# A change to a kernel

A Trainium2 kernel in Tile. Each change is traced through the code before it is run; then its result is given, and at the end why.

## The inputs

From the reference program:

~~~python
D_MODEL = 1024
BATCH = 1
SEQ = 512
DEPTH = 1
H_A = 8
DK_A = 64
DV_A = 64
W_A = H_A * DV_A
CONV_K = 4
CHUNK = 64
H_B = 8
DH_B = 64
W_B = H_B * DH_B
HI = 8
DI = 64
TOPK_MAX = 256
Q_BLOCK = 128
ROT_DIM = DH_B // 4
ROPE_THETA = 500000.0
D_FF = 2816
PLE_DIM = 256
EPS = 1e-6
MIX_SIZES = (W_A, W_A, W_A, W_A, H_A, H_A,
             W_B, W_B, W_B, HI * DI, DI, HI,
             D_MODEL, D_MODEL)
MIX_COLS = sum(MIX_SIZES)
kernel_name = "hybrid_gdn_dsa_macaron_layer"
_drawn_inputs = setup_inputs
def setup_inputs(seed: int = 0) -> dict:
    key = jax.random.key(seed)
    ks = iter(jax.random.split(key, 40))
    f32 = jnp.float32
    L, D = DEPTH, D_MODEL
    def nrm(shape, fan_in):
        return jax.random.normal(next(ks), shape, f32) * (fan_in ** -0.5)
    def gain(shape):
        return 1.0 + 0.02 * jax.random.normal(next(ks), shape, f32)
    x = jax.random.normal(next(ks), (BATCH, SEQ, D), f32)
    p = jax.random.normal(next(ks), (DEPTH, BATCH, SEQ, PLE_DIM), f32)
    a_log = jnp.log(jax.random.uniform(next(ks), (L, H_A), f32, 1.0, 16.0))
    dt = jnp.exp(jax.random.uniform(next(ks), (L, H_A), f32, math.log(0.001), math.log(0.1)))
    dt_bias = dt + jnp.log(-jnp.expm1(-dt))
    return {
        "x": x,
        "p": p,
        "ffn1_norm_pre": gain((L, D)),
        "ffn1_norm_post": gain((L, D)),
        "ffn1_w_in": nrm((L, D, 2 * D_FF), D),
        "ffn1_w_out": nrm((L, D_FF, D), D_FF),
        "mix_norm_pre": gain((L, D)),
        "mix_norm_post": gain((L, D)),
        "mix_w_in": nrm((L, D, MIX_COLS), D),
        "conv_w": nrm((L, CONV_K, 3 * W_A), CONV_K),
        "a_log": a_log,
        "dt_bias": dt_bias,
        "dn_norm_g": gain((L, DV_A)),
        "idx_k_norm_g": gain((L, DI)),
        "w_br_a": nrm((L, W_A, D), W_A),
        "w_br_b": nrm((L, W_B, D), W_B),
        "mix_w_out": nrm((L, D, D), D),
        "ffn2_norm_pre": gain((L, D)),
        "ffn2_norm_post": gain((L, D)),
        "ffn2_w_in": nrm((L, D, 2 * D_FF), D),
        "ffn2_w_out": nrm((L, D_FF, D), D_FF),
        "ple_norm_pre": gain((L, D)),
        "ple_norm_post": gain((L, D)),
        "ple_w_gate": nrm((L, D, D), D),
        "ple_w_proj": nrm((L, PLE_DIM, D), PLE_DIM),
    }
def setup_inputs(seed=0):
    import zlib
    import numpy as np
    out = dict(_drawn_inputs(seed))
    spreads = {}
    factors = {'ffn1_norm_post': 3.006,
     'mix_norm_post': 4.682,
     'dn_norm_g': 16.342,
     'idx_k_norm_g': 30.776,
     'ffn2_norm_pre': 22.813,
     'ffn2_norm_post': 35.961,
     'ple_norm_pre': 32.154,
     'ple_norm_post': 23.688}
    for name, (base, spread) in spreads.items():
        noise = np.random.default_rng([zlib.crc32(name.encode()), seed]).standard_normal(out[name].shape)
        drawn = base * np.exp(spread * noise) if base else spread * noise
        out[name] = __import__('jax').numpy.asarray(drawn.astype(out[name].dtype))
    for name, factor in factors.items():
        out[name] = (out[name] * factor).astype(out[name].dtype)
    return out
~~~

## The kernel

This version passes the check below. Parts that the changes do not touch are left out, as marked.

~~~python
from contextlib import ExitStack
import concourse.bass as bass
import concourse.tile as tile
from concourse import mybir
from concourse._compat import with_exitstack
F32 = mybir.dt.float32
F32R = mybir.dt.float32r
AF = mybir.ActivationFunctionType
ALU = mybir.AluOpType
AX = mybir.AxisListType
PSUM = bass.MemoryType.PSUM
DRAM = bass.MemoryType.DRAM
T = 512
D = 1024
KT = 8
FT = 22
EPS = 1e-6
BIG = 1e30
FILL = -3.3e38
TAKEN = -3.4e38
C_ID, C_G, C_TRI, C_CB, C_COS, C_SIN = 0, 128, 136, 264, 392, 424
C_N = 456
P_CONV, P_ALOG, P_DT, P_DN, P_IK = 0, 48, 56, 64, 128
P_N = 192
G_F1, G_MIX, G_F2, G_PLE = 0, 2, 4, 6
@with_exitstack
def layer_kernel(ctx, tc, x, pT, wf1, wo1, wfm, wsm, wtm, wbr, wout, wf2, wo2, wgate, wproj,
                 gains, consts, params, out, dbg=None):
    nc = tc.nc
    V, A, G, PE, SY = nc.vector, nc.scalar, nc.gpsimd, nc.tensor, nc.sync
    cp = ctx.enter_context(tc.tile_pool(name="cp", bufs=1))
    wp = ctx.enter_context(tc.tile_pool(name="wp", bufs=3))
    up = ctx.enter_context(tc.tile_pool(name="up", bufs=1))
    sp = ctx.enter_context(tc.tile_pool(name="sp", bufs=2))
    hp = ctx.enter_context(tc.tile_pool(name="hp", bufs=1))
    dp = ctx.enter_context(tc.tile_pool(name="dp", bufs=1, space=DRAM))
    pp_ = ctx.enter_context(tc.tile_pool(name="psum", bufs=4, space=PSUM))
    class Env:
        pass
    env = Env()
    def pool(name, side="left"):
        return tc.tile_pool(name=name, bufs=1, reuse_waits="tile", side=side)
    def mmp(name="mm"):
        return pp_.tile([128, 512], F32, name=name, tag="mm")
    def axp(name="ax"):
        return pp_.tile([128, 512], F32, name=name, tag="ax")
    def dump(name, ap):
        if dbg is not None and name in dbg:
            SY.dma_start(dbg[name], ap)
    cst = cp.tile([128, C_N], F32, name="cst")
    prm = cp.tile([128, P_N], F32, name="prm")
# ... lines 52 to 56 left out
    ones = cp.tile([128, 128], F32, name="ones")
    V.memset(ones, 1.0)
    mhalf = cp.tile([128, 32], F32, name="mhalf")
    V.memset(mhalf, -0.5)
    def rsqrt(out_, in_, n, inner=None):
        e = mhalf[:, :n]
        if inner:
            e = e.rearrange("p (a b) -> p a b", b=inner)
        G.tensor_tensor(out_, in_, e, op=ALU.pow)
    def gain_row(i):
        return bass.AP(tensor=gains.tensor, offset=gains.offset + i * D, ap=[[0, 128], [1, D]])
    def wchunk(src, n=1024, dst=None):
        raw = wp.tile([128, 1024], F32, name="raw", tag="raw", bufs=2)
        SY.dma_start(raw[:, :n], src)
        if dst is None:
            hi = wp.tile([128, 1024], F32R, name="whi", tag="whi", bufs=3)
            lo = wp.tile([128, 1024], F32R, name="wlo", tag="wlo", bufs=3)
        else:
            hi, lo = dst
        A.copy(hi[:, :n], raw[:, :n])
        V.tensor_sub(lo[:, :n], raw[:, :n], hi[:, :n].bitcast(F32))
        return hi, lo
    def mm3(ps, l, r, start, stop):
        PE.matmul(ps, l[0], r[0], start=start, stop=False)
        PE.matmul(ps, l[0], r[1], start=False, stop=False)
        PE.matmul(ps, l[1], r[0], start=False, stop=stop)
    def cols(pair, a, b):
        return pair[0][:, a:b], pair[1][:, a:b]
    def tr(dst, src, n=128):
        PE.transpose(dst, src, ident[:n, :n])
    SEG = (slice(0, 256), slice(256, 512))
    ALL = slice(0, T)
    def new_u():
        return (up.tile([128, KT, T], F32R, name="uhi"), up.tile([128, KT, T], F32R, name="ulo"))
    def u_at(u, k, n):
        return u[0][:, k, n], u[1][:, k, n]
    def inv_rms(ss, half):
        ms = sp.tile([128, 1], F32, name="ms", bufs=4)
        f = 4.0 if half else 1.0
        V.tensor_scalar(ms, ss, f / D, f * EPS, op0=ALU.mult, op1=ALU.add)
        r = sp.tile([128, 1], F32, name="rinv", bufs=4)
        rsqrt(r, ms, 1)
        return r
    def first_u(tt, h, u, t):
        hs = sp.tile([128, 1], F32, name="hs", bufs=4)
# ... lines 102 to 104 left out
        for j in range(2):
            pt = axp("put")
            for i in range(4):
                k = 4 * j + i
                tr(pt[:, i * 128:(i + 1) * 128], t[:, k * 128:(k + 1) * 128])
            for i in range(4):
                k = 4 * j + i
# ... lines 112 to 116 left out
    def make_u(tt, h, gn, u, t):
        hs = sp.tile([128, 1], F32, name="hs", bufs=4)
# ... lines 119 to 122 left out
        for j in range(2):
            pt = axp("put")
            for i in range(4):
                k = 4 * j + i
                tr(pt[:, i * 128:(i + 1) * 128], t[:, k * 128:(k + 1) * 128])
            pv = pt.rearrange("p (a b) -> p a b", b=128)
            ks = slice(4 * j, 4 * j + 4)
            A.copy(u[0][:, ks, tk], pv)
            V.tensor_sub(u[1][:, ks, tk], pv, u[0][:, ks, tk].bitcast(F32))
    def out_proj(nj, load, lhs, order1, order2, held, half, ys, gp, finish, evac=None, lead=0, held0=0):
        sums = [sp.tile([128, 2], F32, name=f"sums{tt}", bufs=1) for tt in range(4)]
        junk = env.tail.tile([128, T], F32, name="junk")
        def part(ps, tt, w, j, start, stop):
            tk = slice(tt * 128, tt * 128 + 128)
            for i in range(2):
                mm3(ps, lhs(2 * j + i, tk), cols(w, i * 512, i * 512 + 512), start and i == 0, stop and i == 1)
        def done(tt, ch, ps):
            c = slice(ch * 512, ch * 512 + 512)
            src = ps
            if evac is not None:
                src = evac(tt, c, ps)
            A.activation(junk, src, AF.Square, accum_out=sums[tt][:, ch:ch + 1])
            V.tensor_tensor(ys[tt][:, c], src, gp[:, c], op=ALU.mult)
        def close(tt):
            ss = sp.tile([128, 1], F32, name="ss", bufs=4)
            V.tensor_tensor(ss, sums[tt][:, 0:1], sums[tt][:, 1:2], op=ALU.add)
            finish(tt, inv_rms(ss, half))
        for ch, order in ((0, order1), (1, order2)):
# ... lines 151 to 170 left out
    def start_tiles(tiles, u):
        for si, n in enumerate(SEG):
            for i, (w, r, ev) in enumerate(tiles):
                ps = (mmp if si == 0 else axp)("p0")
                for k in range(KT):
                    mm3(ps[:r, n], cols(w, k * r, (k + 1) * r), u_at(u, k, n), k == 0, k == KT - 1)
                ev(n, ps)
    def sandwich_tail(h, ys, gn, u):
        def finish(tt, r):
            V.scalar_tensor_tensor(h[:, tt, :], ys[tt], r, h[:, tt, :], op0=ALU.mult, op1=ALU.add)
            make_u(tt, h, gn, u, ys[tt])
        return finish
    def start_weights(fp, wf, n, slots):
        for i in range(n):
            dst = None
            if i >= slots:
                c = 14 + 2 * (i - slots)
                dst = (fp.tile([128, 1024], F32R, name=f"xh{i}", tag=f"hid{c}"),
                       fp.tile([128, 1024], F32R, name=f"xl{i}", tag=f"hid{c + 1}"))
            yield wchunk(wf[i], dst=dst)
    def ffn(fp, wf, wo, h, u, gi, gn_i, first):
        env.tail = fp
        hid = [None] * FT
        g = {}
        def ev(f, part):
            def run(n, ps):
                if part == 0:
                    if f == 2 and len(first) == 6:
                        t = g[f] = fp.tile([128, T], F32, name="gt", tag="gt")
                    else:
                        t = g[f] = sp.tile([128, T], F32, name="gt", tag="t512", bufs=2)
                    A.activation(t[:, n], ps[:, n], AF.Silu)
                else:
                    t = g[f]
                    V.tensor_tensor(t[:, n], ps[:, n], t[:, n], op=ALU.mult)
                    A.copy(hid[f][:, 0, n], t[:, n])
                    V.tensor_sub(hid[f][:, 1, n], t[:, n], hid[f][:, 0, n].bitcast(F32))
            return run
        def hid_tile(f):
            return fp.tile([128, 2, T], F32R, name=f"hid{f}")
# ... lines 211 to 222 left out
        gp = fp.tile([128, D], F32, name="gp")
        gn = fp.tile([128, D], F32, name="gn")
        A.dma_start(gp, gain_row(gi))
        A.dma_start(gn, gain_row(gn_i))
        ys = [fp.tile([128, D], F32, name=f"ys{tt}") for tt in range(4)]
        u2 = new_u()
        def load(ch, j, a):
            dst = None
            if a is not None:
                dst = [fp.tile([128, 1024], F32R, name=f"xo{a}{i}", tag=f"hid{14 + 2 * a + i}") for i in range(2)]
            return wchunk(wo[ch, j], dst=dst)
# ... lines 234 to 237 left out
    hdram = dp.tile([128, 4, D], F32, name="hdram")
    gd = dp.tile([16, 128, T], F32, name="gd")
    ybd = dp.tile([128, KT, T], F32, name="ybd")
    dgd = dp.tile([4, 32, 32, 32], F32, name="dgd")
    zd = dp.tile([4, 32, 32, 32], F32, name="zd")
    rowd = dp.tile([2, 4, 8, 128], F32, name="rowd")
    h = hp.tile([128, 4, D], F32, name="h", tag="hz")
    with pool("f1") as fp:
        xt = [fp.tile([128, D], F32, name=f"ys{i}") for i in range(2)]
# ... lines 247 to 249 left out
        gn = fp.tile([128, D], F32, name="gn")
# ... lines 251 to 269 left out
    with pool("mx") as mx:
        mix_pool = ExitStack()
        mp = mix_pool.enter_context(pool("mixp"))
        sm = mp.tile([128, 4, 88], F32, name="sm")
        def fm_mm(ps, w):
            for k in range(KT):
                mm3(ps, cols(w, k * 128, (k + 1) * 128), u_at(u, k, ALL), k == 0, k == KT - 1)
        def conv_mm(j):
            w = wchunk(wfm[j])
            ps = mmp("pc")
            fm_mm(ps, w)
            y = sp.tile([128, T], F32, name="cy", tag="t512", bufs=2)
            cw = prm[:, P_CONV + 4 * j:P_CONV + 4 * j + 4]
            A.activation(y, ps, AF.Copy, scale=cw[:, 3:4])
            for i in (2, 1, 0):
                d = 3 - i
                V.scalar_tensor_tensor(y[:, d:], ps[:, :T - d], cw[:, i:i + 1], y[:, d:], op0=ALU.mult, op1=ALU.add)
            if j < 8:
                dst = (qT, kT)[j // 4][:, j % 4, :]
            else:
                dst = mx.tile([128, T], F32, name="vfm", tag="gst", bufs=3)
            A.activation(dst, y, AF.Silu)
            return dst
        def conv_tr(j, dst):
            pr = j % 4
            pt = axp("pct")
            for c in range(4):
                tr(pt[:, c * 128:c * 128 + 128], dst[:, c * 128:c * 128 + 128])
            pt = pt.rearrange("p (c h d) -> p c h d", h=2, d=64)
            hs = slice(2 * pr, 2 * pr + 2)
            def by_head(a):
                return a[:, :, hs][:, :, :, None].to_broadcast([128, 4, 2, 64])
            def tok(a):
                return a[:, :, pr * 128:pr * 128 + 128].rearrange("p c (h d) -> p c h d", d=64)
            if j < 8:
                sq = mx.tile([128, T], F32, name="sq", tag="grl", bufs=2).rearrange("p (c h d) -> p c h d", h=2, d=64)
                A.activation(sq, pt, AF.Square)
                V.tensor_reduce((ssq, ssk)[j // 4][:, :, hs], sq, axis=AX.X, op=ALU.add)
            if j >= 8:
                V.tensor_tensor(tok(vbt), pt, by_head(rkb), op=ALU.mult)
            elif j >= 4:
                V.tensor_tensor(tok(kd), pt, by_head(ex[:, 2]), op=ALU.mult)
        def gate_ev(j):
            t = mx.tile([128, T], F32, name="gst", bufs=3)
            def run(n, ps):
                A.activation(t[:, n], ps[:, n], AF.Tanh, scale=0.5)
                if n.stop == T:
                    SY.dma_start(gd[j], t)
            return run
        def gate_tile(j):
            w = wchunk(wfm[12 + j])
            pg = mmp("pg")
            fm_mm(pg, w)
            gate_ev(j)(ALL, pg)
        def gate_load(j):
            t = mx.tile([128, T], F32, name="grl", bufs=2)
            SY.dma_start(t, gd[j])
            return t
        def tm_mm(ps, tt, w):
            for k in range(KT):
                c = (k % 4) * 256
                mm3(ps, u_at(u, k, slice(tt * 128, tt * 128 + 128)), cols(w[k // 4], c, c + 256), k == 0, k == KT - 1)
        def tm_group(g, evac, after=None):
            for ch in range(2):
                w = [wchunk(wtm[4 * g + 2 * ch + i]) for i in range(2)]
                for tt in range(4):
                    ps = mmp("ptm")
                    tm_mm(ps[:, :256], tt, w)
                    evac(tt, slice(ch * 256, ch * 256 + 256), ps[:, :256])
                    if after is not None:
                        after()
        sx = [(mp if t in ("kT", "kd", "qT") else mx).tile([128, 2, 1024], F32R, name=f"sx{t}", tag=t)
              for t in ("kT", "kd", "qT", "oa", "ol")]
        sx = [(t[:, 0], t[:, 1]) for t in sx]
        smT = sp.tile([128, T], F32, name="smT", tag="t512", bufs=2)
        xqi = mp.tile([128, 4, T], F32, name="xqi", tag="vbt")
# ... lines 346 to 352 left out
        for si, n in enumerate(SEG):
            psum = (mmp if si == 0 else axp)
            def gate(j):
                ps = psum("p0")
                for k in range(KT):
                    mm3(ps[:, n], cols(w_g[j], k * 128, (k + 1) * 128), u_at(u, k, n), k == 0, k == KT - 1)
                gev[j](n, ps)
            def small():
                ps = psum("p0")
                for k in range(KT):
                    mm3(ps[:88, n], cols(w_s, k * 88, (k + 1) * 88), u_at(u, k, n), k == 0, k == KT - 1)
                A.copy(smT[:88, n], ps[:88, n])
            if si == 1:
                small()
# ... lines 367 to 383 left out
        qT = mp.tile([128, 4, T], F32, name="qT", tag="qT")
        pst = axp("psmt")
        for tt in range(4):
            tr(pst[:, tt * 88:(tt + 1) * 88], smT[:88, tt * 128:(tt + 1) * 128], 88)
        A.copy(sm, pst[:, 0:352].rearrange("p (t c) -> p t c", c=88))
        dump("sm", sm)
        def rope(x, hd):
            xv = x.rearrange("p t (h d) -> p t h d", d=64)
            a, b = xv[:, :, :, 0:8], xv[:, :, :, 8:16]
            cb = cos[:, :, None, :].to_broadcast([128, 4, hd, 8])
            sb = sin[:, :, None, :].to_broadcast([128, 4, hd, 8])
            t = [ap.tile([128, 4, hd, 8], F32, name=f"rp{i}", tag=f"rp{i}_{hd}", bufs=1) for i in range(4)]
            V.tensor_tensor(t[0], a, cb, op=ALU.mult)
            V.tensor_tensor(t[1], b, sb, op=ALU.mult)
            V.tensor_tensor(t[2], b, cb, op=ALU.mult)
            V.tensor_tensor(t[3], a, sb, op=ALU.mult)
            V.tensor_tensor(a, t[0], t[1], op=ALU.subtract)
            V.tensor_tensor(b, t[2], t[3], op=ALU.add)
        hz = hp.tile([128, 2, 4, T], F32, name="hz")
        qbT, kbT = hz[:, 0], hz[:, 1]
        ki = ap.tile([128, 4, 128], F32, name="ki")
        kiT = [ap.tile([128, T], F32R, name=f"kiT{i}") for i in range(2)]
        wq = ap.tile([128, 4, 8], F32, name="wq")
        V.tensor_scalar(wq, sm[:, :, 80:88], 8.0 ** -0.5, None, op0=ALU.mult)
        ks = sm[:, :, 16:80]
        ksq = ap.tile([128, 4, 64], F32, name="ksq", bufs=1)
        A.activation(ksq, ks, AF.Square)
        kss = sp.tile([128, 4], F32, name="kss", bufs=1)
        V.tensor_reduce(kss, ksq, axis=AX.X, op=ALU.add)
        V.tensor_scalar(kss, kss, 1.0 / 64, EPS, op0=ALU.mult, op1=ALU.add)
        rki = sp.tile([128, 4], F32, name="rki", bufs=1)
        rsqrt(rki, kss, 4)
        V.tensor_tensor(ki[:, :, 0:64], ks, rki[:, :, None].to_broadcast([128, 4, 64]), op=ALU.mult)
        V.tensor_tensor(ki[:, :, 0:64], ki[:, :, 0:64],
# ... lines 418 to 420 left out
        def tm_to_fm(src, dst):
            for pr in range(4):
                pt = axp("ptr")
                for tt in range(4):
                    tr(pt[:, tt * 128:(tt + 1) * 128], src[:, tt, pr * 128:(pr + 1) * 128])
                A.copy(dst[:, pr, :], pt)
        def group_rope(g, f, tag, dst, after=None):
            x = ap.tile([128, 4, T], F32, name=f"tm{g}", tag=tag)
            tm_group(g, lambda tt, c, ps: A.activation(x[:, tt, c], ps, AF.Copy, scale=f), after)
            rope(x, 8)
            tm_to_fm(x, dst)
        qiT = [mp.tile([128, 4, T], F32R, name=f"qi{i}", tag=t) for i, t in enumerate(("kT", "kd"))]
        qiT = [qiT[hd // 4][:, hd % 4, :] for hd in range(8)]
        rope(xqi, 8)
        for pr in range(4):
            pt = axp("pqi")
            for tt in range(4):
                tr(pt[:, tt * 128:(tt + 1) * 128], xqi[:, tt, pr * 128:(pr + 1) * 128])
            for i in range(2):
                q = qiT[2 * pr + i]
                own, other = slice(64 * i, 64 * i + 64), slice(64 - 64 * i, 128 - 64 * i)
                A.copy(q[own], pt[own])
                V.tensor_sub(q[other], pt[own], q[own].bitcast(F32))
        pki = axp("pki")
        for tt in range(4):
            tr(pki[:, tt * 128:(tt + 1) * 128], ki[:, tt, :])
        A.copy(kiT[0], pki)
        V.tensor_sub(kiT[1], pki, kiT[0].bitcast(F32))
        works = {}
        for tt in (3, 2, 1):
            S = 128 * (tt + 1)
            sc = tp.tile([128, S], F32, name=f"sc{tt}")
            for hd in range(8):
                pd = axp("pd")
                for i in range(2):
                    PE.matmul(pd[:, :S], qiT[hd][:, tt * 128:(tt + 1) * 128], kiT[i][:, :S], start=i == 0, stop=i == 1)
                rl = tp.tile([128, T], F32, name="rl", tag="at", bufs=3)
# ... lines 458 to 460 left out
                else:
                    V.scalar_tensor_tensor(sc, rl[:, :S], wq[:, tt, hd:hd + 1], sc,
                                           op0=ALU.mult, op1=ALU.add)
            G.affine_select(sc[:, S - 128:S], sc[:, S - 128:S], pattern=[[-1, 128]],
                            compare_op=ALU.is_ge, fill=FILL, base=0, channel_multiplier=1)
# ... lines 466 to 469 left out
        def drip(n):
            for _ in range(min(n, len(rounds))):
                tt, r = rounds.pop(0)
                sc = works[tt]
                m8 = sp.tile([128, 8], F32, name="m8", bufs=3)
                V.max(m8, sc)
                V.match_replace(sc, m8, sc, TAKEN)
                if r == 15:
                    V.tensor_scalar(sc, sc, TAKEN, BIG, op0=ALU.not_equal, op1=ALU.mult)
        def g32(name):
            return mp.tile([128, 4, 8], F32, name=name)
        def bc64(ap_):
            return ap_[:, :, None].to_broadcast([128, 8, 64])
        def v64(ap_):
            return ap_.rearrange("p (h d) -> p h d", d=64)
        xa, ax_, e, s_, s2, acc, g_, beta = [g32(n) for n in ("xa", "axx", "ee", "ss", "s2", "sacc", "gg", "beta")]
        V.tensor_tensor(xa, sm[:, :, 0:8], prm[:, None, P_DT:P_DT + 8].to_broadcast([128, 4, 8]), op=ALU.add)
        V.scalar_tensor_tensor(ax_, xa, -1.0, xa, op0=ALU.mult, op1=ALU.min)
        A.activation(e, ax_, AF.Exp)
        V.tensor_scalar(s_, e, 2.0, None, op0=ALU.add)
        V.reciprocal(s_, s_)
        V.tensor_tensor(s_, s_, e, op=ALU.mult)
        V.tensor_tensor(s2, s_, s_, op=ALU.mult)
        V.tensor_scalar(acc, s2, 1.0 / 17, 1.0 / 15, op0=ALU.mult, op1=ALU.add)
        for d in (13, 11, 9, 7, 5, 3, 1):
            V.tensor_tensor(acc, acc, s2, op=ALU.mult)
            V.tensor_scalar(acc, acc, 1.0 / d, None, op0=ALU.add)
        V.scalar_tensor_tensor(acc, acc, 2.0, s_, op0=ALU.mult, op1=ALU.mult)
        V.scalar_tensor_tensor(acc, xa, 0.0, acc, op0=ALU.max, op1=ALU.add)
        eal = mp.tile([128, 8], F32, name="eal")
        A.activation(eal, prm[:, P_ALOG:P_ALOG + 8], AF.Exp)
        V.scalar_tensor_tensor(g_, acc, -1.0, eal[:, None, :].to_broadcast([128, 4, 8]),
                               op0=ALU.mult, op1=ALU.mult)
        A.activation(beta, sm[:, :, 8:16], AF.Exp, scale=-1.0)
        V.tensor_scalar(beta, beta, 1.0, None, op0=ALU.add)
        V.reciprocal(beta, beta)
        pgc = axp("pgc")
        PE.matmul(pgc[:, 0:32], tri, g_.rearrange("p a b -> p (a b)"), start=True, stop=True)
        PE.matmul(pgc[:, 32:64], ones, g_.rearrange("p a b -> p (a b)"), start=True, stop=True)
        gcs = mp.tile([128, 3, 4, 8], F32, name="gcs")
        A.copy(gcs[:, 0], pgc[:, 0:32].rearrange("p (a b) -> p a b", b=8))
        A.copy(gcs[:, 1], pgc[:, 32:64].rearrange("p (a b) -> p a b", b=8))
        V.tensor_tensor(gcs[:, 2], gcs[:, 1], gcs[:, 0], op=ALU.subtract)
        ex = mp.tile([128, 3, 4, 8], F32, name="ex")
        A.activation(ex, gcs, AF.Exp)
        ngc = g32("ngc")
        V.tensor_scalar(ngc, gcs[:, 0], -1.0, None, op0=ALU.mult)
        dump("gg", g_)
        group_rope(1, -0.125, "tmC", qbT, lambda: drip(1))
        group_rope(2, 1.0, "tmA", kbT, lambda: drip(1))
        vb = tp.tile([128, 4, T], F32, name="vb")
        tm_group(3, lambda tt, c, ps: A.activation(vb[:, tt, c], ps, AF.Copy), lambda: drip(1))
        dsa_pool.close()
        for j in [11,12]:
            gate_tile(j)
            drip(4)
        kT = mp.tile([128, 4, T], F32, name="kT")
        kd = mp.tile([128, 4, T], F32, name="kd")
        ssq, ssk, rq, rk, s8, s82, rkb, sbt = [g32(n) for n in ("ssq", "ssk", "rq", "rk", "s8", "s82", "rkb", "sbt")]
        rows = mp.tile([128, 2, 4, 8], F32, name="rows")
        vbt = mp.tile([128, 4, T], F32, name="vbt")
        gp = gdn_pool.enter_context(pool("gdn"))
        BT = gp.tile([128, 32, 128], F32, name="BT")
        KQs = gp.tile([128, 32, 128], F32, name="KQs")
        def chunk_blocks():
            for c in range(4):
                tk = slice(c * 128, c * 128 + 128)
                us = slice(8 * c, 8 * c + 8)
                kbr = mx.tile([128, 4, 128], F32, name="kbr", tag="grl", bufs=2)
                for hh in range(2):
                    SY.dma_start(kbr[64 * hh:64 * hh + 64], rowd[1, c, hh::2][None].to_broadcast([64, 4, 128]))
                V.tensor_tensor(kbr, kT[:, :, tk], kbr, op=ALU.mult)
                for h4 in range(2):
                    DT = tp.tile([128, 4, 128], F32, name="DT", tag="at", bufs=3)
                    SY.dma_start(DT, rowd[0, c, 4 * h4:4 * h4 + 4][None].to_broadcast([128, 4, 128]))
                    G.affine_select(DT, DT, pattern=[[0, 4], [1, 128]], compare_op=ALU.is_ge, fill=-BIG,
                                    base=0, channel_multiplier=-1)
                    V.tensor_tensor(DT, DT, gcs[:, 0, c, 4 * h4:4 * h4 + 4][:, :, None].to_broadcast([128, 4, 128]),
                                    op=ALU.subtract)
                    A.activation(DT, DT, AF.Exp)
                    pA = [mmp("pA") for _ in range(2)]
                    for i2 in range(2):
                        pr = 2 * h4 + i2
                        for hh in range(2):
                            hb = slice(64 * hh, 64 * hh + 64)
                            PE.matmul(pA[hh][:, i2 * 128:i2 * 128 + 128], kT[hb, pr, tk], kbr[hb, pr, :],
                                      start=True, stop=True)
                            PE.matmul(pA[hh][:, 256 + i2 * 128:384 + i2 * 128], kT[hb, pr, tk], qT[hb, pr, tk],
                                      start=True, stop=True)
                    for hh in range(2):
                        u0 = 8 * c + 4 * h4 + hh
                        d2 = DT[:, hh::2, :]
                        for dst, o in ((BT, 0), (KQs, 256)):
                            V.tensor_tensor(dst[:, u0:u0 + 3:2, :], pA[hh][:, o:o + 256].rearrange("p (a b) -> p a b", b=128),
                                            d2, op=ALU.mult)
                    yield
                for b in range(4):
                    bs = slice(32 * b, 32 * b + 32)
                    SY.dma_start(dgd[b, us].rearrange("u j i -> j u i"), BT[bs, us, bs])
        blocks = chunk_blocks()
        ztmp = gp.tile([128, 256], F32, name="ztmp")
        late = []
        for j in list(range(4, 8)) + list(range(4)) + list(range(8, 12)):
            drip(1)
            late.append((j, conv_mm(j)))
            if j != 4:
                conv_tr(*late.pop(0))
            if j == 0:
                V.tensor_scalar(ssk, ssk, EPS, None, op0=ALU.add)
                rsqrt(rk, ssk, 32, 8)
            if j == 2:
                tc.keep_in_program_order(V.tensor_tensor(rkb, rk, beta, op=ALU.mult))
                V.tensor_copy(rows[:, 0], gcs[:, 0])
                V.tensor_tensor(rows[:, 1], rkb, rk, op=ALU.mult)
                V.scalar_tensor_tensor(sbt, rows[:, 1], -1.0, ex[:, 0], op0=ALU.mult, op1=ALU.mult)
                prow = axp("prow")
                tr(prow[:64, 0:128], rows.rearrange("p s a b -> p (s a b)"))
                rowT = mp.tile([128, 128], F32, name="rowT")
                A.copy(rowT[:64], prow[:64, 0:128])
                SY.dma_start(rowd.rearrange("s a b t -> (s a b) t"), rowT[:64])
            if j >= 10:
                next(blocks)
            if j == 8:
                V.tensor_scalar(ssq, ssq, EPS, None, op0=ALU.add)
                rsqrt(rq, ssq, 32, 8)
            if j == 10:
                tc.keep_in_program_order(V.tensor_scalar(s8, rq, 0.125, None, op0=ALU.mult))
                V.tensor_tensor(s82, s8, s8, op=ALU.mult)
        drip(99)
        for j in [13,14,15]:
            gate_tile(j)
            next(blocks)
        obt = mx.tile([128, 4, T], F32, name="obt", tag="oa")
        units = [(tt, 2 * p + i) for p in range(4) for tt in (3, 0, 2, 1) for i in range(2)]
        ats, pts, pos, rss = {}, {}, {}, {}
        def att_soft(i):
            tt, hd = units[i]
            S = 128 * (tt + 1)
            b, pr = 64 * (hd % 2), hd // 2
            pa = axp("pat")
            PE.matmul(pa[:, :S], qbT[b:b + 64, pr, tt * 128:tt * 128 + 128], kbT[b:b + 64, pr, :S],
                      start=True, stop=True)
            at = tp.tile([128, T], F32, name="at", bufs=3)
            nm = sp.tile([128, 1], F32, name="nm", bufs=4)
            V.tensor_tensor_reduce(at[:, :S], pa[:, :S], bias[tt], 1.0, BIG, ALU.add, ALU.min, nm)
            sm1 = sp.tile([128, 1], F32, name="sm1", bufs=4)
            A.activation(at[:, :S], at[:, :S], AF.Exp, bias=nm, scale=-1.0, accum_out=sm1)
            rs = sp.tile([128, 1], F32, name="rs", bufs=6)
            V.reciprocal(rs, sm1)
            ats[i] = at
            rss[i] = rs
        def att_tr(i):
            tt, hd = units[i]
            S = 128 * (tt + 1)
            at = ats.pop(i)
            ppt = axp("ppt")
            for s_ in range(tt + 1):
                tr(ppt[:, s_ * 128:(s_ + 1) * 128], at[:, s_ * 128:(s_ + 1) * 128])
            pt = tp.tile([128, T], F32, name="pt", bufs=2)
            (A.copy if hd % 4 else V.tensor_copy)(pt[:, :S], ppt[:, :S])
            pts[i] = pt
        def att_pv(i):
            tt, hd = units[i]
            if hd % 2 == 0:
                pos[0] = mmp("pob")
            po, pt = pos[0], pts.pop(i)
            c = slice(64 * (hd % 2), 64 * (hd % 2) + 64)
            for s_ in range(tt + 1):
                PE.matmul(po[:, c], pt[:, s_ * 128:(s_ + 1) * 128], vb[:, s_, hd * 64:(hd + 1) * 64],
                          start=s_ == 0, stop=s_ == tt)
            A.activation(obt[:, tt, hd * 64:hd * 64 + 64], po[:, c], AF.Copy, scale=rss.pop(i))
        def solve():
            dz = mx.tile([128, 2, 32, 32], F32, name="dz", tag="ol")
            Dg, Zt = dz[:, 0], dz[:, 1]
            SY.dma_start(Dg, dgd.rearrange("b u j i -> (b u) j i"))
            V.memset(Zt, 0.0)
            V.memset(Zt.rearrange("p a b -> p (a b)")[:, 0:1024:33], 1.0)
            for j in range(31):
                n, m = j + 1, 31 - j
                tv = ztmp[:, 0:n * m].rearrange("p (a b) -> p a b", b=m)
                V.tensor_tensor(tv, Zt[:, 0:n, j:j + 1].to_broadcast([128, n, m]),
                                Dg[:, j:j + 1, j + 1:32].to_broadcast([128, n, m]), op=ALU.mult)
                V.tensor_tensor(Zt[:, 0:n, j + 1:32], Zt[:, 0:n, j + 1:32], tv, op=ALU.subtract)
            SY.dma_start(zd.rearrange("b u c i -> (b u) c i"), Zt)
            ZC, XC, Z = Dg, Zt, BT
            for b in range(4):
                SY.dma_start(ZC[32 * b:32 * b + 32], zd[b].rearrange("u c i -> c u i"))
            for b in range(4):
                bs = slice(32 * b, 32 * b + 32)
                SY.dma_start(Z[bs, :, bs], zd[b].rearrange("u c i -> c u i"))
            V.transpose(XC.rearrange("p a b -> p (a b)"), ZC.rearrange("p a b -> p (a b)"))
            return ZC, XC, Z
        for i in range(len(units) + 3):
            if i < len(units):
                att_soft(i)
            if i in (2, 4, 6):
                next(blocks, None)
            if i == 7:
                for _ in blocks:
                    pass
                ZC, XC, Z = solve()
            if i == 1:
                conv_tr(*late.pop())
            if 0 <= i - 2 < len(units):
                att_tr(i - 2)
            if 0 <= i - 3 < len(units):
                att_pv(i - 3)
        ob = hp.tile([128, 2, 4, T], F32R, name="ob", tag="hz")
        ob_hi, ob_lo = ob[:, 0], ob[:, 1]
        for tt in range(4):
            tk = slice(tt * 128, tt * 128 + 128)
            pt = axp("pobt")
            for pr in range(4):
                tr(pt[:, pr * 128:pr * 128 + 128], obt[:, tt, pr * 128:pr * 128 + 128])
            pt = pt.rearrange("p (a b) -> p a b", b=128)
            A.activation(ob_hi[:, :, tk], pt, AF.Copy, scale=0.5)
            V.scalar_tensor_tensor(ob_lo[:, :, tk], pt, 0.5, ob_hi[:, :, tk].bitcast(F32), op0=ALU.mult, op1=ALU.subtract)
        att_pool.close()
        gp2 = gdn_pool.enter_context(pool("gdn2", "right"))
        def g2(name, shape=(128, T)):
            return gp2.tile(list(shape), F32, name=name, tag="g2", bufs=7)
        def y_b(m2):
            wb = wchunk(wbr[m2])
            for mi in range(2):
                m = 2 * m2 + mi
                py = mmp("pyb")
                for k in range(4):
                    c = mi * 512 + k * 128
                    mm3(py, cols(wb, c, c + 128), (ob_hi[:, k, :], ob_lo[:, k, :]), k == 0, k == 3)
                t = gate_load(8 + m)
                y = mx.tile([128, T], F32, name="yb", tag="gst", bufs=3)
                V.scalar_tensor_tensor(y, t, 1.0, py, op0=ALU.add, op1=ALU.mult)
                SY.dma_start(ybd[:, m, :], y)
        oah = mx.tile([128, 4, 4, 128], F32R, name="oah", tag="oa")
        zs = gp2.tile([128, 4, T], F32, name="zs")
        zs = [zs[:, tt] for tt in range(4)]
        for m2 in range(1):
            y_b(m2)
        tm_group(4, lambda tt, c_, ps: A.activation(zs[tt][:, c_], ps, AF.Silu))
        for tt in range(4):
            G.tensor_tensor(v64(zs[tt]), v64(zs[tt]),
                            prm[:, None, P_DN:P_DN + 64].to_broadcast([128, 8, 64]), op=ALU.mult)
        Sb = [sp.tile([128, 4, 128], F32, name=f"S{i}", tag="t512", bufs=2) for i in range(2)]
# ... lines 713 to 715 left out
        def levels(c):
            us = slice(8 * c, 8 * c + 8)
            pw = axp("pw")
            for i in range(8):
                u_ = 8 * c + i
                for p0 in (0, 64):
                    PE.matmul(pw[p0 + 32:p0 + 64, i * 32:i * 32 + 32], BT[p0:p0 + 32, u_, p0 + 32:p0 + 64],
                              XC[p0:p0 + 32, u_, :], start=True, stop=True, tile_position=(p0, p0 + 32))
            yield
            WN = g2("WN", (128, 2, 8, 32))
            W, NX = WN[:, 0], WN[:, 1]
            for p0 in (32, 96):
                A.copy(W[p0:p0 + 32], pw[p0:p0 + 32, 0:256].rearrange("p (a b) -> p a b", b=32))
            pdx = axp("pdx")
            for i in range(8):
                u_ = 8 * c + i
                for p0 in (32, 96):
                    PE.matmul(pdx[p0:p0 + 32, i * 32:i * 32 + 32], ZC[p0:p0 + 32, u_, :], W[p0:p0 + 32, i, :],
                              start=True, stop=True, tile_position=(p0, p0))
            yield
            XW = g2("XW", (128, 8, 64))
            X11 = XW[0:64]
            V.memset(X11[0:32, :, 32:64], 0.0)
            V.tensor_copy(X11[0:32, :, 0:32], XC[0:32, us, :])
            V.tensor_copy(X11[32:64, :, 32:64], XC[32:64, us, :])
            V.tensor_scalar(X11[32:64, :, 0:32], pdx[32:64, 0:256].rearrange("p (a b) -> p a b", b=32), -1.0, None, op0=ALU.mult)
            A.mul(NX[96:128], pdx[96:128, 0:256].rearrange("p (a b) -> p a b", b=32), -1.0)
            A.mul(NX[32:64], pdx[32:64, 0:256].rearrange("p (a b) -> p a b", b=32), -1.0)
            for p0 in (96, 32):
                V.transpose(Z[p0 - 32:p0, us, p0:p0 + 32], NX[p0:p0 + 32])
            pw2 = axp("pw2")
            for i in range(8):
                PE.matmul(pw2[64:128, i * 64:i * 64 + 64], BT[0:64, 8 * c + i, 64:128], X11[:, i, :],
                          start=True, stop=True, tile_position=(0, 64))
            yield
            W2 = XW
            A.copy(W2[64:128], pw2[64:128].rearrange("p (a b) -> p a b", b=64))
            pdz = axp("pdz")
            for i in range(8):
                PE.matmul(pdz[0:64, i * 64:i * 64 + 64], W2[64:128, i, :], Z[64:128, 8 * c + i, 64:128],
                          start=True, stop=True, tile_position=(64, 0))
            V.tensor_scalar(Z[0:64, us, 64:128], pdz[0:64].rearrange("p (a b) -> p a b", b=64), -1.0, None, op0=ALU.mult)
        def chain(c):
            tk = slice(c * 128, c * 128 + 128)
            S0, S1 = Sb[c % 2], Sb[(c + 1) % 2]
            KQ = KQs[:, 8 * c:8 * c + 8]
            if c > 0:
                pP = axp("pP")
                for pr in range(4):
                    PE.matmul(pP[:, pr * 128:pr * 128 + 128], kT[:, pr, tk], S0[:, pr, :], start=True, stop=True)
                rhs = g2("rhs")
                V.tensor_tensor(v64(rhs), v64(pP), bc64(sbt[:, c, :]), op=ALU.mult)
                V.tensor_tensor(rhs, rhs, vbt[:, c, :], op=ALU.add)
                finish_b(c - 1)
            else:
                rhs = vbt[:, 0, :]
            pvn = axp("pvn")
            for hd in range(8):
                hc = slice(hd * 64, hd * 64 + 64)
                m = PE.matmul(pvn[:, hc], Z[:, 8 * c + hd, :], rhs[:, hc], start=True, stop=True)
                if hd == 7:
                    marks.append(m)
            vn = g2("vn")
            A.copy(vn, pvn)
            if c < 3:
                pS = axp("pS")
                for pr in range(4):
                    cc = slice(pr * 128, pr * 128 + 128)
                    PE.matmul(pS[:, cc], kd[:, c, cc], vn[:, cc], start=True, stop=True)
                for hh in range(2):
                    hb = slice(64 * hh, 64 * hh + 64)
                    V.tensor_tensor(S1[hb, :, hb], S0[hb, :, hb],
                                    ex[hb, 1, c, hh::2][:, :, None].to_broadcast([64, 4, 64]), op=ALU.mult)
                    V.tensor_tensor(S1[hb, :, hb], S1[hb, :, hb],
                                    pS.rearrange("p (a b) -> p a b", b=128)[hb, :, hb], op=ALU.add)
            o = g2("o")
            if c > 0:
                pQ = axp("pQ")
                for pr in range(4):
                    PE.matmul(pQ[:, pr * 128:pr * 128 + 128], qT[:, pr, tk], S0[:, pr, :], start=True, stop=True)
                V.tensor_tensor(v64(o), v64(pQ), bc64(ex[:, 0, c, :]), op=ALU.mult)
            po = axp("po")
            for hd in range(8):
                hc = slice(hd * 64, hd * 64 + 64)
                PE.matmul(po[:, hc], KQ[:, hd, :], vn[:, hc], start=True, stop=True)
            if c > 0:
                V.tensor_tensor(o, o, po, op=ALU.add)
            else:
                A.copy(o, po)
            if c > 0:
                finish_c(c - 1)
            osq = g2("osq")
            A.activation(osq, o, AF.Square)
            fa = sp.tile([128, 8], F32, name="fa", bufs=2)
            V.tensor_reduce(fa, v64(osq), axis=AX.X, op=ALU.add)
            V.scalar_tensor_tensor(fa, fa, 1.0 / 64, s82[:, c, :], op0=ALU.mult, op1=ALU.mult)
            V.tensor_scalar(fa, fa, EPS, None, op0=ALU.add)
            rsqrt(fa, fa, 8)
            os_[c] = o, fa
        def finish_b(c):
            o, fa = os_[c]
            tc.keep_in_program_order(V.tensor_tensor(fa, fa, s8[:, c, :], op=ALU.mult))
            V.tensor_tensor(v64(o), v64(o), bc64(fa), op=ALU.mult)
            V.tensor_tensor(o, o, zs[c], op=ALU.mult)
        def finish_c(c):
            o, _ = os_[c]
            pot = axp("pot")
            for pr in range(4):
                t = PE.transpose(pot[:, pr * 128:pr * 128 + 128], o[:, pr * 128:pr * 128 + 128], ident)
                if pr == 0:
                    tc.keep_in_program_order(t)
            pot = pot.rearrange("p (a b) -> p a b", b=128)
            A.activation(oah[:, c], pot, AF.Copy, scale=0.5)
            V.scalar_tensor_tensor(oal[:, c], pot, 0.5, oah[:, c].bitcast(F32), op0=ALU.mult, op1=ALU.subtract)
        steps = [levels(c) for c in range(4)]
        for _ in range(4):
            for g in steps:
                next(g, None)
        oal = mx.tile([128, 4, 4, 128], F32R, name="oal", tag="ol")
        for c in range(4):
# ... lines 836 to 840 left out
        for i, j in enumerate(["y","y","y",0,1,2,3,4,5,6,7]):
            with (tc.issue_after(marks[pin[i]].ins) if i in pin else ExitStack()):
                if j == "y":
                    y_b(next(ym))
                else:
                    gate_tile(j)
        gdn_pool.close()
        mix_pool.close()
        with pool("tail") as tl:
            env.tail = tl
            mgh = tl.tile([128, KT, T], F32R, name="mgh")
            mgl = tl.tile([128, KT, T], F32R, name="mgl")
            gpt = tl.tile([128, D], F32, name="gp")
            gnt = tl.tile([128, D], F32, name="gn")
            ys = [tl.tile([128, D], F32, name=f"ys{tt}") for tt in range(2)]
            ys += [tl.tile([128, D], F32, name=f"ys{tt}") for tt in range(2, 4)]
            h = hp.tile([128, 4, D], F32, name="h2", tag="hz")
            for tt in range(4):
                SY.dma_start(h[:, tt, :], hdram[:, tt, :])
            for m2 in range(4):
                wb = wchunk(wbr[4 + m2])
                for mi in range(2):
# ... lines 863 to 868 left out
                    ybm = mx.tile([128, T], F32, name="ybm", tag="gst", bufs=3)
# ... lines 870 to 878 left out
            xo = {0: [tl.tile([128, 1024], F32R, name=f"xo{i}") for i in range(2)],
                  1: [tl.tile([128, 1024], F32R, name=f"xp{i}") for i in range(2)],
                  2: [tl.tile([128, 1024], F32R, name=f"xq{i}") for i in range(2)]}
# ... lines 882 to 891 left out
    def proj_mm(w, psum):
        out_ = []
        for tt in range(4):
            ps = psum("pj")
            tk = slice(tt * 128, tt * 128 + 128)
            for k in range(2):
                mm3(ps, (pt_[0][:, k, tk], pt_[1][:, k, tk]), cols(w, k * 512, k * 512 + 512), k == 0, k == 1)
            out_.append(ps)
        return out_
    pj = [proj_mm(wpj[0], mmp), proj_mm(wpj[1], axp)]
    with pool("pl") as pp:
        env.tail = pp
        wg = [(pp.tile([128, 1024], F32R, name=f"wgh{i}"), pp.tile([128, 1024], F32R, name=f"wgl{i}"))
              for i in range(6)]
        gp = pp.tile([128, D], F32, name="gp")
        A.dma_start(gp, gain_row(G_PLE + 1))
        proj = [pp.tile([128, D], F32, name=f"pj{tt}") for tt in range(4)]
        ys = [pp.tile([128, D], F32, name=f"ys{tt}") for tt in range(4)]
# ... lines 910 to 912 left out
        def load(ch, j, a):
            return wchunk(wgate[ch, j], dst=wg[j] if ch == 0 else wg[2 + j] if j >= 2 else None)
        def sig_mul(tt, c, ps):
            A.activation(ys[tt][:, c], ps, AF.Tanh, scale=0.5)
            V.scalar_tensor_tensor(proj[tt][:, c], ys[tt][:, c], 1.0, proj[tt][:, c], op0=ALU.add, op1=ALU.mult)
            return proj[tt][:, c]
        def finish(tt, r):
            for c in (slice(0, 512), slice(512, 1024)):
                V.scalar_tensor_tensor(h[:, tt, c], ys[tt][:, c], r, h[:, tt, c], op0=ALU.mult, op1=ALU.add)
                SY.dma_start(out[tt][:, c], h[:, tt, c])
        out_proj(4, load, lambda k, tk: u_at(u, k, tk), list(range(4)), list(range(4)), 4, False, ys, gp, finish,
                 evac=sig_mul, lead=2)
_G = ["ffn1_norm_pre", "ffn1_norm_post", "mix_norm_pre", "mix_norm_post",
      "ffn2_norm_pre", "ffn2_norm_post", "ple_norm_pre", "ple_norm_post"]
_ARGS = ["x", "pT", "wf1", "wo1", "wfm", "wsm", "wtm", "wbr", "wout", "wf2", "wo2", "wgate", "wproj",
# ... lines 928 to 936 left out
    def fm(w):
        k, n = w.shape
        return w.reshape(k // 128, 128, n // 128, 128).transpose(2, 1, 0, 3).reshape(n // 128, 128, k)
    def ffn_in(w):
        g, u = fm(w[:, :2816]), fm(w[:, 2816:])
        return np.stack([g, u], axis=1).reshape(44, 128, 1024)
    out = {}
    def tm(w):
        k, n = w.shape
        return w.reshape(k // 256, 2, 128, 2, 512).transpose(3, 0, 2, 1, 4).reshape(2, k // 256, 128, 1024)
# ... lines 947 to 983 left out
def kernel(**inputs):
    import numpy as np
    import concourse.bacc as bacc
    from concourse.bass_utils import run_bass_kernel_spmd
    nc = bacc.Bacc("TRN2", target_bir_lowering=False, num_devices=1)
    arrays = _layout(**inputs)
    args = [nc.dram_tensor(n, arrays[n].shape, F32, kind="ExternalInput").ap() for n in _ARGS]
    args.append(nc.dram_tensor("out", (4, 128, 1024), F32, kind="ExternalOutput").ap())
    with tile.TileContext(nc, schedule_with_timeline_sim=True) as tc:
        layer_kernel(tc, *args)
    r = run_bass_kernel_spmd(nc, [arrays], core_ids=[0])
    return np.asarray(r.results[0]["out"]).reshape(1, 512, 1024)
~~~

## The check

Each version is built for the chip and then run in the instruction-level simulator with its race detector on. The run must end, and the outputs must be finite and agree with the reference within bounds. A version can fail by a data race, a semaphore race, a deadlock, NaN or inf, wrong values, a read of memory that it has not written, or a refusal by the build. The simulator fills memory that was never written with NaN and refuses most reads of bytes that still belong to an earlier tile. Tile gives a tile its slot at its first write; tiles of one tag take their slots in the order in which the code first writes them, while other ready work may be reordered; a deadlock over slots is found when the kernel is built.

## Change 1, to the kernel above

~~~diff
--- before.py
+++ after.py
@@ -23,6 +23,10 @@
 P_CONV, P_ALOG, P_DT, P_DN, P_IK = 0, 48, 56, 64, 128
 P_N = 192
 G_F1, G_MIX, G_F2, G_PLE = 0, 2, 4, 6
+ORDER = """
+g11 d4 g12 d4 c4 c5 c6 c7 c0 c1 c2 c3 c8 c9 c10 b1 c11 b1 d99 g13 b1 g14 b1 g15 b1
+a2 t0 a1 b1 a2 b1 a1 b9 s0 a99
+"""
 @with_exitstack
 def layer_kernel(ctx, tc, x, pT, wf1, wo1, wfm, wsm, wtm, wbr, wout, wf2, wo2, wgate, wproj,
                  gains, consts, params, out, dbg=None):
@@ -520,9 +524,6 @@
         vb = tp.tile([128, 4, T], F32, name="vb")
         tm_group(3, lambda tt, c, ps: A.activation(vb[:, tt, c], ps, AF.Copy), lambda: drip(1))
         dsa_pool.close()
-        for j in [11,12]:
-            gate_tile(j)
-            drip(4)
         kT = mp.tile([128, 4, T], F32, name="kT")
         kd = mp.tile([128, 4, T], F32, name="kd")
         ssq, ssk, rq, rk, s8, s82, rkb, sbt = [g32(n) for n in ("ssq", "ssk", "rq", "rk", "s8", "s82", "rkb", "sbt")]
@@ -568,37 +569,6 @@
                     SY.dma_start(dgd[b, us].rearrange("u j i -> j u i"), BT[bs, us, bs])
         blocks = chunk_blocks()
         ztmp = gp.tile([128, 256], F32, name="ztmp")
-        late = []
-        for j in list(range(4, 8)) + list(range(4)) + list(range(8, 12)):
-            drip(1)
-            late.append((j, conv_mm(j)))
-            if j != 4:
-                conv_tr(*late.pop(0))
-            if j == 0:
-                V.tensor_scalar(ssk, ssk, EPS, None, op0=ALU.add)
-                rsqrt(rk, ssk, 32, 8)
-            if j == 2:
-                tc.keep_in_program_order(V.tensor_tensor(rkb, rk, beta, op=ALU.mult))
-                V.tensor_copy(rows[:, 0], gcs[:, 0])
-                V.tensor_tensor(rows[:, 1], rkb, rk, op=ALU.mult)
-                V.scalar_tensor_tensor(sbt, rows[:, 1], -1.0, ex[:, 0], op0=ALU.mult, op1=ALU.mult)
-                prow = axp("prow")
-                tr(prow[:64, 0:128], rows.rearrange("p s a b -> p (s a b)"))
-                rowT = mp.tile([128, 128], F32, name="rowT")
-                A.copy(rowT[:64], prow[:64, 0:128])
-                SY.dma_start(rowd.rearrange("s a b t -> (s a b) t"), rowT[:64])
-            if j >= 10:
-                next(blocks)
-            if j == 8:
-                V.tensor_scalar(ssq, ssq, EPS, None, op0=ALU.add)
-                rsqrt(rq, ssq, 32, 8)
-            if j == 10:
-                tc.keep_in_program_order(V.tensor_scalar(s8, rq, 0.125, None, op0=ALU.mult))
-                V.tensor_tensor(s82, s8, s8, op=ALU.mult)
-        drip(99)
-        for j in [13,14,15]:
-            gate_tile(j)
-            next(blocks)
         obt = mx.tile([128, 4, T], F32, name="obt", tag="oa")
         units = [(tt, 2 * p + i) for p in range(4) for tt in (3, 0, 2, 1) for i in range(2)]
         ats, pts, pos, rss = {}, {}, {}, {}
@@ -659,21 +629,49 @@
                 SY.dma_start(Z[bs, :, bs], zd[b].rearrange("u c i -> c u i"))
             V.transpose(XC.rearrange("p a b -> p (a b)"), ZC.rearrange("p a b -> p (a b)"))
             return ZC, XC, Z
-        for i in range(len(units) + 3):
-            if i < len(units):
-                att_soft(i)
-            if i in (2, 4, 6):
-                next(blocks, None)
-            if i == 7:
-                for _ in blocks:
-                    pass
-                ZC, XC, Z = solve()
-            if i == 1:
-                conv_tr(*late.pop())
-            if 0 <= i - 2 < len(units):
-                att_tr(i - 2)
-            if 0 <= i - 3 < len(units):
-                att_pv(i - 3)
+        late = []
+        def conv(j):
+            drip(1)
+            late.append((j, conv_mm(j)))
+            if j != 4:
+                conv_tr(*late.pop(0))
+            if j == 0:
+                V.tensor_scalar(ssk, ssk, EPS, None, op0=ALU.add)
+                rsqrt(rk, ssk, 32, 8)
+            if j == 2:
+                tc.keep_in_program_order(V.tensor_tensor(rkb, rk, beta, op=ALU.mult))
+                V.tensor_copy(rows[:, 0], gcs[:, 0])
+                V.tensor_tensor(rows[:, 1], rkb, rk, op=ALU.mult)
+                V.scalar_tensor_tensor(sbt, rows[:, 1], -1.0, ex[:, 0], op0=ALU.mult, op1=ALU.mult)
+                prow = axp("prow")
+                tr(prow[:64, 0:128], rows.rearrange("p s a b -> p (s a b)"))
+                rowT = mp.tile([128, 128], F32, name="rowT")
+                A.copy(rowT[:64], prow[:64, 0:128])
+                SY.dma_start(rowd.rearrange("s a b t -> (s a b) t"), rowT[:64])
+            if j == 8:
+                V.tensor_scalar(ssq, ssq, EPS, None, op0=ALU.add)
+                rsqrt(rq, ssq, 32, 8)
+            if j == 10:
+                tc.keep_in_program_order(V.tensor_scalar(s8, rq, 0.125, None, op0=ALU.mult))
+                V.tensor_tensor(s82, s8, s8, op=ALU.mult)
+        def attention():
+            for i in range(len(units) + 3):
+                if i < len(units):
+                    att_soft(i)
+                if 0 <= i - 2 < len(units):
+                    att_tr(i - 2)
+                if 0 <= i - 3 < len(units):
+                    att_pv(i - 3)
+                yield
+        att_steps, sol = attention(), []
+        def att(n):
+            for _ in range(n):
+                next(att_steps, None)
+        run = {"c": conv, "g": gate_tile, "a": att, "d": drip, "b": lambda n: [next(blocks, None) for _ in range(n)],
+               "t": lambda n: conv_tr(*late.pop()), "s": lambda n: sol.extend(solve())}
+        for step in ORDER.split():
+            run[step[0]](int(step[1:]))
+        ZC, XC, Z = sol
         ob = hp.tile([128, 2, 4, T], F32R, name="ob", tag="hz")
         ob_hi, ob_lo = ob[:, 0], ob[:, 1]
         for tt in range(4):
~~~

### Trace

1. The diff in order.
   - Hunk 1: a module string `ORDER` is added. No buffer.
   - Hunk 2: the loop `for j in [11,12]` with `gate_tile(j)`, `drip(4)` leaves its place after `dsa_pool.close()`. Tags raw, whi, wlo, mm, gst; DRAM `gd`; m8 and the `sc` tiles.
   - Hunk 3: the conv loop, `drip(99)` and the gates 13 to 15 leave. Tags t512, gst, grl, ax, mm, at; `rowd`, `dgd`, `BT`, `KQs`, `vbt`, rows, rkb, s8.
   - Hunk 4: the attention loop becomes `attention()`, the conv body becomes `conv(j)`, and a dispatcher runs `ORDER`; `ZC, XC, Z = sol`. Tags at, pt, mm, ax, oa, ol.

2. Dispatcher and names. `step[0]` picks from c, g, a, d, b, t, s, and `int(step[1:])` gives the number; every token of `ORDER` parses ("g11" to 11, "s0" to 0). `conv` assigns only locals (`prow`, `rowT`); `ssk`, `rk`, `rkb`, `rows`, `sbt`, `s8`, `s82`, `gcs` and `ex` are enclosing names set before the dispatcher runs. `run` is also a local name inside `ev` and `gate_ev`, in their own scopes. `sol.extend(solve())` puts three items in `sol`, and unpacking takes three. `levels` reads ZC, XC, Z from the enclosing scope, assigned ahead of it. The names resolve.

3. Order of convs. Tokens: c4 c5 c6 c7 c0 c1 c2 c3 c8 c9 c10 c11, equal to the removed list. By hand: c4 appends only; c5 appends and transposes 4; c0 transposes 7, so `ssk` is full before `V.tensor_scalar(ssk, ssk, EPS...)`. c8 transposes 3, so `ssq` is full before `rq`. c9 transposes 8, which reads `rkb` in `by_head(rkb)`, written at c2. c11 transposes 10 and leaves (11, dst), which t0 pops once. Every producer precedes its reader.

4. Does `g11 d4 g12 d4` in its new place touch anything opened in between? The statements now ahead of it are `tile()` calls for kT, kd, ssq and the other `g32` tiles of its line, rows, vbt, BT, KQs, ztmp and obt, plus entry of pool "gdn". A tile gets its slot at first write, and none of these is written until c4 (the generator body starts at the first b). `gate_tile` takes raw, whi, wlo, mm and gst, and `drip` takes m8 and works[tt]; none belongs to `dsa_pool` by name of use, since the `sc` tiles are in `tp`, which attention uses later too. First writes per tag keep their sequence: gst gets g11, g12, vfm8. No change of order in any tag.

5. Swap at c10. Previously `next(blocks)` came before `s8`; now `conv(10)` issues `tc.keep_in_program_order(V.tensor_scalar(s8, rq, ...))` and `s82` first, then b1. Could pinning it earlier form a cycle? `s8` needs `rq`, made by `G.tensor_tensor` from `ssq` at c8, with no input from a block. The block needs kT, qT, gcs and `rowd`, whose write was issued at c2, and never s8. The block's GpSimd work, `G.affine_select(DT...)`, now simply follows. There is no edge back, so no cycle.

6. Count of block resumptions. `chunk_blocks` has 4 x 2 = 8 yields; the DMA of `dgd[b, us]` for c = 3 runs on the ninth `next`. New: b1 after c10, after c11, after g13, g14, g15 makes 5. After `a2 t0 a1` b1 is the 6th; after the next `a2` the 7th. b9 gives the 8th (chunk 3, h4 = 1), the 9th (last `dgd` DMAs, generator ends) and seven `None`. `s0` follows, so `SY.dma_start(Dg, dgd...)` in `solve` comes after all four chunks are written. Had b9 given only one resumption, chunk 3 would be missing; it gives two.

7. Attention count. `units` has 4 x 4 x 2 = 32, so 35 steps. a2 is i = 0, 1; a1 is 2; a2 is 3, 4; a1 is 5; a99 runs 6 to 34 and the rest are `None`. i = 34 does `att_pv(31)` before its yield. `obt` is complete before the `pobt` transposes. `conv_tr(11)` at t0 comes after `att_soft(1)`, its old place.

8. Tag "at", bufs=3, shared by DT and at. Could the moved b leave four live tiles in a circle? At i = 2: soft2 makes at0, at1, at2 live; then `att_tr(0)` frees at0; then b1 makes DT with at1 and at2 live, three in all. Before, DT came ahead of `att_tr(0)`, the tighter order. At i = 3 soft3 needs DT or at1 back. DT is released by the V products with pA, which need `rowd`, kT, qT and gcs, nothing of at3. At i = 4: soft4, tr2, then b1 with at3, at4 and DT, three. After i = 5: tr3 done, at4 and at5 live, DT third. Slot pressure is met at each place.

9. PSUM tag mm, four bufs. pob is held from an even pv to the odd one. b1 after i = 2: no pob yet. b1 after i = 4: pv0 and pv1 done. b9 follows i = 5, where pv2 opened a pob; one block adds two pA, three of four. pA is released by `V.tensor_tensor(dst[...], pA[hh]...)`. Tag ax: pa, ppt and pct are each drained in their own step. tp pt, bufs=2: tr(i-2) while pv(i-3) pending is two, as `att_tr` and `att_pv` keep their spacing. rs, bufs=6, holds at most i-3..i, four. These fit.

10. Tag gst, bufs=3: vfm11 is held from c11 to t0 while g13, g14, g15 cycle through the other two slots, each released by `SY.dma_start(gd[j], t)`. Tag grl, bufs=2: kbr lives through both halves of a chunk; `sq` occurs only for j < 8, already past at the first b. No waiter needs kbr's owner to go on.

11. `solve` is now after i = 5 instead of inside i = 7. Does it overwrite something still in use? It writes `dz` (tag ol) and, by DMA, diagonal blocks `Z[bs, :, bs]` of BT. The earlier readers of those blocks are the `dgd` DMAs, issued before it; attention reads qbT, kbT, vb and bias, not BT or dz. The Trainium skill's DMA page says that two DMAs on one queue are not ordered and that the completion semaphore is what orders them; here `dgd`, `zd` and BT are tiles, whose overlaps are tracked and given waits, so the dgd write to Dg read and the BT read to Z write both carry one. The later `oal`, also tag ol, is written after `levels` has issued its reads of XC and ZC.

12. bias after drips: `d99` empties `rounds` before a2, so the r == 15 rewrite of each `sc` by `V.tensor_scalar(... TAKEN, BIG ...)` precedes attention. The dripping sequence 4, 4, twelve ones, 99 is the former one. The lines that build `rounds` and `bias` are left out and untouched.

13. Weighing. The edit is a respelling of the order, with three real moves: gates 11 and 12 after pool entry, s8 ahead of a block, and blocks plus `solve` slightly shifted among attention steps. The riskiest new access is `solve` reading `dgd` earlier; it is closed by b9 giving the 8th and 9th resumptions before s0. Slot counts for at and mm ease or stay. What remains is unknown scheduler behaviour. The forecast is a pass.

Verdict before the run: it passes the check (chance of passing: 93 in 100).

### Result

The version passed the check.

## Why change 1 passed

A near version produced NaN or inf:

~~~text
NonfiniteError: dgd_84 has 32768 nan elements, 25%
~~~

From that version to this one:

~~~diff
--- before.py
+++ after.py
@@ -26,5 +26,5 @@
 ORDER = """
 g11 d4 g12 d4 c4 c5 c6 c7 c0 c1 c2 c3 c8 c9 c10 b1 c11 b1 d99 g13 b1 g14 b1 g15 b1
-a2 t0 a1 b1 a2 b1 a2 b1 s0 a99
+a2 t0 a1 b1 a2 b1 a1 b9 s0 a99
 """
 @with_exitstack
~~~

The easiest place to break is the end of `chunk_blocks`. It has 4 x 2 = 8 yields, and the copies `SY.dma_start(dgd[b, us]...)` of a chunk stand after its second yield, so those of c = 3 run only on the ninth resumption. The removed loop guaranteed it with `for _ in blocks: pass` before `solve()`. Now the count is spelled in `ORDER`: five `b1` up to g15, two more in the attention line, then `b9`, which gives resumptions 8 and 9 and seven `None` through `next(blocks, None)`. `s0` comes after that.

The near version had `b1 a2 b1 a2 b1 s0`: 5 + 3 = 8 resumptions. Block (c = 3, h4 = 1) was computed, but its copies to `dgd` were never issued before `solve` read `dgd.rearrange("b u j i -> (b u) j i")`. The message fits exactly: `us` covers 8 of 32 units, and 4 x 8 x 32 x 32 = 32768 of 131072 elements, 25%. The deciding rule comes from Python generator semantics in the code, plus the check's NaN fill of unwritten memory. The near diff also moved one attention step (`a2` to `a1`), which does not write `dgd`.

On a chip. No chip run of this version is shown, and a pass in the simulator leaves that open.

The trace in hindsight. The forecast was right. Step 6 decided it: nine resumptions are needed, seven come before `b9`, and the last two fall before `s0`. It even named the neighbouring failure, chunk 3 missing if only one more resumption came, and the near run shows that. The pass settles, for the simulator, the doubts over the "at", mm and gst slots and the pinned `s8` in steps 5, 8, 9 and 10. Step 4 rests partly on left-out lines for what `dsa_pool` holds, and step 12 on those that build `rounds` and `bias`.

To carry over. When a loop that exhausts a generator is replaced by a counted schedule, count the resumptions as yields plus one if writes stand after the last yield, and check that the last one precedes the first reader.
